# A change to a kernel

A Trainium2 kernel in raw Bass. Each change is traced through the code before it is run; then its result is given, and at the end why.

## The inputs

From the reference program:

~~~python
D_MODEL = 1024
BATCH = 1
SEQ = 512
DEPTH = 1
DEC_BATCH = 8
DEC_SEQ = 1
PAST_LEN = 4096
PAGE_SIZE = 128
N_META = 16
RWKV_WIDTH = D_MODEL // 2
RWKV_HEAD_DIM = 64
RWKV_HEADS = RWKV_WIDTH // RWKV_HEAD_DIM
DECAY_LORA = 64
AAA_LORA = 64
GATE_LORA = 128
SHIFT_WIDTH = 3 * RWKV_WIDTH + DECAY_LORA + AAA_LORA + GATE_LORA
LNX_EPS = 64e-5
RET_WIDTH = D_MODEL // 2
RET_HEADS = 4
RET_KEY_DIM = RET_WIDTH // RET_HEADS
RET_VAL_DIM = RET_WIDTH // RET_HEADS
RET_CHUNK = 128
ROPE_BASE = 10000.0
IN_WIDTH = SHIFT_WIDTH + 4 * RET_WIDTH + 2 * D_MODEL
N_GROUPS = 4
EXPERTS_PER_GROUP = 4
N_EXPERTS = N_GROUPS * EXPERTS_PER_GROUP
TOP_K = 2
EXPERT_FF = 256
RMS_EPS = 1e-6
kernel_name = "rwkv7_retention_hier_moe_step"
F32 = jnp.float32
_drawn_inputs = setup_inputs
def setup_inputs(seed: int = 0) -> dict:
    key = jax.random.key(seed)
    ks = jax.random.split(key, 40)
    n = lambda i, shape, s: jax.random.normal(ks[i], shape, F32) * s
    L = DEPTH
    return {
        'x_prompt': n(0, (BATCH, SEQ, D_MODEL), 1.0),
        'x_sample': n(1, (DEC_BATCH, DEC_SEQ, D_MODEL), 1.0),
        'state_wkv': n(2, (L, DEC_BATCH, RWKV_HEADS, RWKV_HEAD_DIM, RWKV_HEAD_DIM), 1.0),
        'state_shift': n(3, (L, DEC_BATCH, SHIFT_WIDTH), 1.0),
        'state_ret': n(4, (L, DEC_BATCH, RET_HEADS, RET_KEY_DIM, RET_VAL_DIM), 0.5),
        'meta_tokens': n(5, (N_META, D_MODEL), 1.0),
        'norm1_g': 1.0 + n(6, (L, D_MODEL), 0.05),
        'w_in': n(7, (L, D_MODEL, IN_WIDTH), D_MODEL ** -0.5),
        'shift_mu': jax.random.uniform(ks[8], (L, SHIFT_WIDTH), F32),
        'decay_w0': jax.random.uniform(ks[9], (L, RWKV_WIDTH), F32, -6.0, 1.0),
        'decay_up': n(10, (L, DECAY_LORA, RWKV_WIDTH), 0.1),
        'aaa_a0': n(11, (L, RWKV_WIDTH), 0.1),
        'aaa_up': n(12, (L, AAA_LORA, RWKV_WIDTH), 0.5 * AAA_LORA ** -0.5),
        'gate_up': n(13, (L, GATE_LORA, RWKV_WIDTH), GATE_LORA ** -0.5),
        'k_k': 0.85 + n(14, (L, RWKV_WIDTH), 0.05),
        'k_a': 1.0 + n(15, (L, RWKV_WIDTH), 0.05),
        'r_k': n(16, (L, RWKV_HEADS, RWKV_HEAD_DIM), 0.1),
        'lnx_w': 1.0 + n(17, (L, RWKV_WIDTH), 0.05),
        'lnx_b': n(18, (L, RWKV_WIDTH), 0.01),
        'w_branch_a': n(19, (L, RWKV_WIDTH, D_MODEL), RWKV_WIDTH ** -0.5),
        'w_branch_b': n(20, (L, RET_WIDTH, D_MODEL), RET_WIDTH ** -0.5),
        'w_out': n(21, (L, D_MODEL, D_MODEL), D_MODEL ** -0.5),
        'norm2_g': 1.0 + n(22, (L, D_MODEL), 0.05),
        'router_group_w': n(23, (L, D_MODEL, N_GROUPS), D_MODEL ** -0.5),
        'router_group_b': n(24, (L, N_GROUPS), 0.01),
        'router_expert_w': n(25, (L, D_MODEL, N_EXPERTS), D_MODEL ** -0.5),
        'router_expert_b': n(26, (L, N_EXPERTS), 0.01),
        'expert_w_gate': n(27, (L, N_EXPERTS, D_MODEL, EXPERT_FF), D_MODEL ** -0.5),
        'expert_w_up': n(28, (L, N_EXPERTS, D_MODEL, EXPERT_FF), D_MODEL ** -0.5),
        'expert_w_down': n(29, (L, N_EXPERTS, EXPERT_FF, D_MODEL), EXPERT_FF ** -0.5),
        'final_norm_g': 1.0 + n(30, (D_MODEL,), 0.05),
    }
def setup_inputs(seed=0):
    import zlib
    import numpy as np
    out = dict(_drawn_inputs(seed))
    spreads = {}
    factors = {'lnx_b': 5.41, 'router_group_b': 7.312, 'router_expert_b': 8.0}
    for name, (base, spread) in spreads.items():
        noise = np.random.default_rng([zlib.crc32(name.encode()), seed]).standard_normal(out[name].shape)
        drawn = base * np.exp(spread * noise) if base else spread * noise
        out[name] = jnp.asarray(drawn.astype(out[name].dtype))
    for name, factor in factors.items():
        out[name] = (out[name] * factor).astype(out[name].dtype)
    return out
~~~

## The kernel

This version passes the check below. Parts that the changes do not touch are left out, as marked.

~~~python
import math
from contextlib import ExitStack
import numpy as np
import concourse.bass as bass
from concourse import mybir
F32 = mybir.dt.float32
I32 = mybir.dt.int32
BF16 = mybir.dt.bfloat16
ALU = mybir.AluOpType
ACT = mybir.ActivationFunctionType
AX = mybir.AxisListType
P = 128
D = 1024
KD = D // P
META, SEQ, NB = 16, 512, 8
TP = META + SEQ
T = TP + NB
# ... lines 18 to 30 left out
TT = (T + P - 1) // P
# ... lines 32 to 34 left out
NPASS = NE * CAP // P
NWE = 6
UNUSED = 4096
LATE = 3
# ... lines 39 to 121 left out
def order():
# ... lines 123 to 220 left out
    def norms(g):
# ... lines 222 to 304 left out
def hybrid_step(nc, I, O):
    with ExitStack() as ctx:
        E = ctx.enter_context
        sem_names = set()
        def sem(name):
            assert name not in sem_names
            sem_names.add(name)
            return E(nc.semaphore(name))
        NARENA = 51840
        arena = E(nc.sbuf_tensor("arena", [P, NARENA], F32))
        top = [0]
        def at(n, *dims, start=None):
            if start is None:
                start = top[0]
                top[0] += n
            assert start + n <= NARENA, (start, n)
            a = arena[:, start:start + n]
            if len(dims) == 2:
                return a.rearrange("p (a b) -> p a b", a=dims[0])
            if len(dims) == 3:
                return a.rearrange("p (a b c) -> p a b c", a=dims[0], b=dims[1])
            if len(dims) == 4:
                return a.rearrange("p (a b c d) -> p a b c d", a=dims[0], b=dims[1], c=dims[2])
            return a
# ... lines 329 to 340 left out
        base = top[0]
# ... lines 342 to 354 left out
        top[0] = base
# ... lines 356 to 371 left out
        top[0] = raw0
# ... lines 373 to 393 left out
        top[0] = max(top[0], raw0 + 4096 + 6144)
# ... lines 395 to 399 left out
        lnx_eps = at(1)
        dummy = at(1)
# ... lines 402 to 414 left out
        ident, bones, ones, perm = cc("ident"), cc("bones"), cc("ones"), cc("perm")
        psum = E(nc.psum_tensor("psum", [P, 4096], F32))
        def bank(b, n=512, rows=P):
            return psum[0:rows, 512 * b:512 * b + n]
# ... lines 419 to 487 left out
        def job_ps(step, n=HT, rows=P):
            return bank(SLOT[step][0], n, rows)
# ... lines 490 to 507 left out
        def bc(a, n):
            return a.unsqueeze(len(a.shape)).broadcast_to(list(a.shape) + [n])
        def pairs(a):
            return a.unsqueeze(1).broadcast_to([a.shape[0], NP] + list(a.shape[1:]))
        a0, a1, u_gone = base + KD * KD * P, base + KD * KD * P + 6144, vec_end + 6144
        we = [at(6144, start=x) for x in (a0, a1, base, mg0, vec_end, raw0 + 4096)]
        assert a0 + 6144 * 2 <= raw0 + 4096 and raw0 + 4096 + 6144 <= mg0
        w_gu = [x[:, 0:4096].rearrange("p (k f) -> p k f", k=KD) for x in we]
        w_dn = [x[:, 4096:6144].rearrange("p (f d) -> p f d", f=2) for x in we]
        x2t = at(TT * D, TT, D, start=raw0 + 4096)
        xf = at(TT * D, TT, D, start=vec_end)
        late = at(LATE * D, LATE, D, start=raw0 + 4096)
        top[0] = a1 + 6144
# ... lines 521 to 523 left out
        assert top[0] <= raw0 + 4096
        yo = at(2 * D, 2, D, start=base + 6144)
        assert base + 6144 + 2 * D <= a0
        fin = [yo[:, 0, :], yo[:, 1, :], at(D, start=vec_end + TT * D)]
        assert (TT + 1) * D <= 6144
        junk = at(D, start=mg0 + 6144)
        assert mg0 + 6144 + D <= mg0 + 2 * KD * T
        top[0] = mg0 + 6144 + D
# ... lines 532 to 548 left out
        assert top[0] <= mg0 + 2 * KD * T
        top[0] = u_gone
        g_row = at(D)
        ug0 = top[0]
# ... lines 553 to 558 stand in the diff
        quad = at(20)
        bias = at(20)
        lg = at(TT * 20, TT, 20)
        ll = at(NS * 4, NS, 4)
        gt = at(NS * 16, NS, 4, 4)
        eq = at(NS * 16, NS, 4, 4)
        mx = at(NS)
        ssq = at(TT)
# ... lines 567 to 573 stand in the diff
        onehot = E(nc.sbuf_tensor("onehot", [P, 2, TT, P], BF16))
        to_pass = E(nc.sbuf_tensor("to_pass", [P, 2 * TT, 2, NPASS], BF16))
        w_pass = E(nc.sbuf_tensor("w_pass", [P, 2 * TT, 3, NPASS], BF16))
# ... lines 577 to 580 left out
        eps2 = E(nc.sbuf_tensor("eps2", [P, 1], F32))
        fs = E(nc.sbuf_tensor("fs", [P, TT + LATE + 1], F32))
        rs = E(nc.sbuf_tensor("rs", [P, TT + LATE], F32))
        u2_dram = nc.dram_tensor("u2_rows", [T, D], F32, kind="Internal").ap()
        x2_dram = nc.dram_tensor("x2_rows", [T, D], F32, kind="Internal").ap()
# ... lines 586 to 589 left out
        d_ld = sem("d_ld")
# ... lines 591 to 607 left out
        def rows_of(t):
            return LASTT if t == TT - 1 else P
        def u2_rows(t):
            return (yo if t // 2 == 1 else u2b)[0:rows_of(t), t % 2, :]
        def load_gu(eng, i):
            eng.dma_start(we[i % NWE][:, 0:4096], I["w_gu"][expert_at(i)]).then_inc(s_we[i % NWE], 16)
        def load_dn(eng, i):
            eng.dma_start(we[i % NWE][:, 4096:6144], I["w_dn"][expert_at(i)]).then_inc(s_wd[i % NWE], 16)
# ... lines 616 to 618 left out
        def route(dve, v, run, tt):
            dve.wait_ge(d_rt, 2)
            run(v.reciprocal(rstd[:, 2:TT], rstd[:, 2:TT]), d_rc)
            dve.wait_ge(d_lg, 1)
            for t in range(TT):
                n = rows_of(t)
                run(v.scalar_tensor_tensor(lg[0:n, t, :], bank(6, 512, n)[:, 20 * t:20 * t + 20], rstd[0:n, t:t + 1],
                                           bias[0:n], ALU.mult, ALU.add))
            run(v.tensor_copy(ll[:, 0:TT, :], lg[:, :, 0:4]))
            run(v.tensor_copy(ll[:, TT:NS, :].rearrange("p (t g) e -> p t (g e)", t=TT), lg[:, :, 4:20]))
            run(v.tensor_reduce(mx, ll, AX.X, ALU.max))
            me = bc(ll, 4)
# ... lines 631 to 633 left out
            tt(ll, ll, bc(mx, 4), ALU.subtract, s=d_ll)
            tt(eq, eq, cc("tie", 4, 4).unsqueeze(1).broadcast_to([P, NS, 4, 4]))
            tt(gt, gt, eq, ALU.add)
            run(v.tensor_reduce(rank, gt, AX.X, ALU.add))
            run(v.tensor_scalar(ga, rank[:, 0:TT, :], 0.5, None, ALU.is_lt))
            tt(ga, ga, bc(cc("valid"), 4))
            gax = bc(ga.rearrange("p t g -> p (t g)"), 4)
            for i in range(2):
                fv = ff[:, i].rearrange("p t (g e) -> p (t g) e", g=NG)
                run(v.scalar_tensor_tensor(fv, rank[:, TT:NS, :], float(i), gax, ALU.is_equal, ALU.mult))
            tt(selb[:, :, :], ff[:, 0], ff[:, 1], ALU.add, s=d_sel)
            tt(tq, ff, cc("code").unsqueeze(1).unsqueeze(1).broadcast_to([P, 2, TT, NE]))
            run(v.tensor_reduce(first, tq, AX.X, ALU.add))
# ... lines 647 to 649 left out
            run(v.tensor_reduce(place, tq, AX.X, ALU.add))
            run(v.tensor_reduce(cnt[:, 0:1], bank(7)[:, NE * TT:NE * TT + NE], AX.X, ALU.max))
            tt(cnt[:, 1:ROUNDS], cnt[:, 0:1].broadcast_to([P, ROUNDS - 1]), cc("more"), ALU.is_gt)
            run(v.tensor_reduce(cnt[:, 6:7], cnt[:, 1:ROUNDS], AX.X, ALU.add))
            run(v.tensor_scalar(n_rounds[:, :], cnt[:, 6:7], 1.0, None, ALU.add), d_n)
# ... lines 655 to 657 left out
        def _(sp):
            def half_of_x(hf):
                for k in range(0, KD, 2):
                    sp.dma_start(u[:, k:k + 2, cols(hf)], I["x"][:, k:k + 2, cols(hf)]).then_inc(s_x[hf][k // 2], 16)
            half_of_x(0)
            half_of_x(1)
            sp.dma_start(con[:, 0:NFIRST], I["con"][:, 0:NFIRST]).then_inc(s_load, 16)
            sp.dma_start(vec, I["vec"]).then_inc(s_load, 16)
            def tables():
                for dst, src in ((con[:, NFIRST + P:NKEEP], I["con"][:, NFIRST + P:NKEEP]), (con1, I["con"][:, NKEEP:NCON]), (shs, I["sh0"]), (up_wa, I["up_wa"]),
                                 (up_g, I["up_g"])):
                    sp.dma_start(dst, src).then_inc(s_load2, 16)
            def weights(i):
# ... lines 671 to 675 left out
                sp.dma_start(wt[:, i % NW, 0:nk, :], I["w_" + KINDS[kind]][m]).then_inc(s_w[i % NW], 16)
            for i in range(len(WTILES)):
                if i == 2:
                    tables()
                if i == NW:
                    sp.dma_start(s_new, I["rets0"]).then_inc(s_rets, 16)
                if i == 14 + NW:
                    sp.wait_ge(s_sn, RH)
                    sp.wait_ge(s_roq, RH)
                    sp.dma_start(O["rets"], s_new).then_inc(s_out, 16)
                if i == 15 + NW:
                    for h in range(RH):
                        job_read(sp, ("j_rst", h))
                    sp.dma_start(O["retp"], ret_st).then_inc(s_out, 16)
                if i == 16 + 8:
                    sp.wait_ge(s_ph, 1)
                    sp.dma_start(ws, I["wkv0"]).then_inc(s_sld, 16)
                weights(i)
                if i == WIDX[("j_bb", 7, 0)] + NW:
                    job_done(sp, ("j_bb", 7, 1))
                    sp.dma_start(w_ba[0], I["w_ba"][0:4].rearrange("m p k c -> p m k c")).then_inc(s_ba[0], 16)
            sp.wait_ge(s_st, NCH + 1)
            sp.wait_ge(s_ps, 2 * NCH)
            sp.dma_start(w_ba[1], I["w_ba"][4:8].rearrange("m p k c -> p m k c")).then_inc(s_ba[1], 16)
            sp.dma_start(O["wkvp"], st[:, NCH % 2]).then_inc(s_out, 16)
            sp.wait_ge(s_raw, SHIFT_TILES)
            sp.dma_start(O["shift"], sh).then_inc(s_out, 16)
            sp.wait_ge(s_ws, NP)
            sp.dma_start(O["wkvs"], ws).then_inc(s_out, 16)
            sp.wait_ge(s_ys, NP)
            for i in range(2):
                m = slice(4 * i, 4 * i + 4)
                sp.dma_start(w_out[:, m], I["w_out"][m].rearrange("m p k c -> p m k c")).then_inc(s_wo[i], 16)
                if i == 0:
                    for q in range(2):
                        job_done(sp, ("j_proj", GA0 + 7, q))
                    sp.dma_start(u, I["x"]).then_inc(s_xr, 16)
                    for dst, src in ((wr[:, :, 0:20], I["w_r"]), (bias, I["b_r"])):
                        sp.dma_start(dst, src).then_inc(d_ld, 16)
            sp.wait_ge(s_out, 16 * 5)
# ... lines 716 to 721 stand in the diff
                sp.wait_ge(d_xc, t + 1)
                sp.dma_start(x2_dram[t * P:t * P + rows_of(t), :], x2t[0:rows_of(t), t, :]).then_inc(d_x2w, 16)
            def u2_out(t):
                sp.wait_ge(d_u2, t + 1)
                sp.dma_start(u2_dram[t * P:t * P + rows_of(t), :], u2_rows(t)).then_inc(d_u2w[t % 2], 16)
# ... lines 727 to 735 left out
        def _(pe):
# ... lines 737 to 759 left out
            for step in STEPS:
# ... lines 761 to 781 left out
                elif kind in ("j_vt", "j_kt", "j_t4"):
# ... lines 783 to 787 left out
                    else:
                        pe.wait_ge(s_kq, ROPES.index(("j_rope", RH + h, 1)) + 1)
# ... lines 790 to 809 left out
                elif kind == "rs_b":
                    h = step[1]
                    pe.wait_ge(s_sn, h + 1)
                    pe.wait_ge(s_kq, ROPES.index(("j_rope", h, 1)) + 1)
# ... lines 814 to 823 left out
                elif kind == "j_score":
# ... lines 825 to 827 left out
                    pe.wait_ge(s_kq, ROPES.index(("j_rope", RH + h, 1)) + 1)
# ... lines 829 to 857 left out
                elif kind == "j_lora":
# ... lines 859 to 861 left out
                    rows = {"w": slice(0, 64), "a": slice(64, P), "g": slice(0, P)}[k]
# ... lines 863 to 1114 left out
        def _(act):
            own = [0]
            def run(ins, s=None):
                if s is None:
                    own[0] += 1
                    ins.then_inc(s_act, 1)
                    act.wait_ge(s_act, own[0])
                else:
                    ins.then_inc(s, 1)
# ... lines 1124 to 1127 left out
            for step in STEPS:
# ... lines 1129 to 1184 left out
                elif kind == "j_orms":
                    _, h, hf = step
                    job_done(act, step)
                    f(tmp[:, h, cols(hf)], job_ps(step), ACT.Sqrt, scale=1.0 / P, bias=eps, s=free)
                elif kind == "lora_in":
# ... lines 1190 to 1192 left out
                    f(gd, gd, ACT.Sigmoid, s=s_lin)
                elif kind == "j_lora":
# ... lines 1195 to 1198 left out
                    else:
                        f((ly if k == "w" else b_f)[:, p, cols(hf)], job_ps(step), ACT.Sigmoid,
                          bias=vv("w0" if k == "w" else "a0", p), s=free)
                elif kind == "j_kkn":
                    job_done(act, step)
                    f(tmp[:, step[1], cols(step[2])], job_ps(step), ACT.Sqrt, s=free)
                elif kind == "wk_e":
# ... lines 1206 to 1214 left out
                    f(ep[:, c % 2, :, 1:w + 1], ly[:, :, t0:t0 + w], ACT.Exp, scale=-DECAY, s=s_e)
                    f(en[:, :, 0:w], ly[:, :, t0:t0 + w], ACT.Exp, scale=DECAY, s=s_e)
                    if c == 0:
                        f(wsmp, ly[:, :, TP:T], ACT.Exp, scale=-DECAY, s=s_sw)
# ... lines 1219 to 1245 left out
                elif kind == "j_mean":
                    job_read(act, step)
                    f(un(tmp, step[1]), un(ly, step[1]), ACT.Square, s=s_vsd)
                elif kind == "j_var":
                    job_done(act, step)
                    n0, _, c0, c1 = VAR[step[1]]
                    if step[1] == 2:
                        f(un(tmp, n0), job_ps(step, NP * (c1 - c0)).rearrange("t (p k) -> t p k", p=NP), ACT.Sqrt,
                          scale=1.0 / 64, bias=lnx_eps, s=free)
                    else:
                        f(tmp[:, 0, c0:c1], job_ps(step, c1 - c0), ACT.Sqrt, scale=1.0 / 64, bias=lnx_eps, s=free)
                elif kind == "x2":
                    act.wait_ge(s_out, 16 * 5)
                    act.wait_ge(d_x, 1)
# ... lines 1260 to 1266 stand in the diff
                        f(junk, x2t[:, t, :], ACT.Square, accum_out=ssq[:, t:t + 1], s=d_ss)
                        act.wait_ge(d_ss, t + 1)
                    f(rstd[:, 0:2], ssq[:, 0:2], ACT.Sqrt, scale=1.0 / D, bias=eps2[:, :], s=d_rt)
                    act.wait_ge(d_rc, 1)
                    for t in range(2):
                        f(u2_rows(t), x2t[:, t, :], ACT.Copy, scale=rstd[:, t:t + 1], s=d_u2)
                elif kind == "route":
# ... lines 1274 to 1276 left out
                    for t in range(2, TT):
                        act.wait_ge(d_x, 2 if t < TT - 1 else 3)
                        n = rows_of(t)
                        f(junk[0:n], src[t - 2], ACT.Square, accum_out=ssq[0:n, t:t + 1], s=d_ss)
                        act.wait_ge(d_ss, t + 1)
                    f(rstd[:, 2:TT], ssq[:, 2:TT], ACT.Sqrt, scale=1.0 / D, bias=eps2[:, :], s=d_rt)
                    act.wait_ge(d_rc, 2)
                    act.wait_ge(d_u2w[0], 16)
                    for t in range(2, TT):
                        n = rows_of(t)
                        f(u2_rows(t), src[t - 2], ACT.Copy, scale=rstd[0:n, t:t + 1], s=d_u2)
                    for t in range(2, TT):
                        n = rows_of(t)
# ... lines 1290 to 1293 left out
        def _(dve):
# ... lines 1295 to 1297 left out
            def run(ins, s=None):
                s = s_dve if s is None else s
                counts[s.name] = counts.get(s.name, 0) + 1
                ins.then_inc(s, 1)
                if s.name in alone:
                    dve.wait_ge(s, counts[s.name])
# ... lines 1304 to 1306 left out
            def tt(out, a, b, op=ALU.mult, s=None):
# ... lines 1308 to 1315 left out
            run(v.memset(lnx_eps, LNX_EPS))
            nsig = 0
            for step in STEPS:
# ... lines 1319 to 1325 left out
                elif kind == "j_norm":
# ... lines 1327 to 1330 left out
                    run(v.reciprocal(tmp[:, 1, cols(hf)], tmp[:, 0, cols(hf)]))
                    for k in range(KD):
                        x = u[:, k, cols(hf)]
                        stt(x, x, vv("norm1_g", k), tmp[:, 1, cols(hf)], ALU.mult, ALU.mult, s=s_u)
# ... lines 1335 to 1530 left out
                elif kind in ("sm_a", "j_sk", "sm_b", "j_sv", "sm_c", "sm_y", "j_sy", "sm_d"):
# ... lines 1532 to 1554 left out
                    elif kind == "sm_d":
                        job_read(dve, ("j_sy", p))
                        run(v.tensor_reduce(ly[:, p, TP:T], a2, AX.X, ALU.add), s_ys)
                    else:
                        ps = job_ps(step, 512).rearrange("k (b v) -> k b v", b=NB)
# ... lines 1560 to 1566 left out
                elif kind == "j_mean":
                    n = step[1]
                    job_done(dve, step)
                    stt(un(ly, n), un_ps(kind, n), -1.0 / 64, un(ly, n), ALU.mult, ALU.add, s=free)
                elif kind == "ln_r":
# ... lines 1572 to 1575 left out
                    if g == 2:
                        run(v.reciprocal(un(tmp, n0), un(tmp, n0)))
                    else:
                        x = tmp[:, 0, c0 + i * (c1 - c0) // 2:c0 + (i + 1) * (c1 - c0) // 2]
                        run(v.reciprocal(x, x), s_rc if i else None)
                elif kind == "j_bc":
# ... lines 1582 to 1584 left out
                    for p in range(p0, p1):
                        y = ly[:, p, c0:c1]
                        run(v.scalar_tensor_tensor(y, y, vv("lnw", p), un_ps(kind, n)[:, p - p0, :], ALU.mult, ALU.mult),
                            free if p == p1 - 1 else None)
                elif kind in ("ln_w", "ln_b"):
# ... lines 1590 to 1593 left out
                    for q in [p] if n < 6 else range(p, p1):
                        x, y = tmp[:, q, c0:c1], ly[:, q, c0:c1]
                        if kind == "ln_w":
                            stt(y, y, vv("lnw", q), x, ALU.mult, ALU.mult)
# ... lines 1598 to 1617 left out
                elif kind == "rt_in":
                    run(v.memset(eps2[:, :], EPS))
                    run(v.tensor_scalar(lost[:, :], cc("valid"), -4096.0, 4096.0, ALU.mult, ALU.add))
                    run(v.memset(ssq, 1.0))
                    run(v.memset(lg, 0.0))
# ... lines 1623 to 1632 stand in the diff
                elif kind == "x2":
                    dve.wait_ge(d_rt, 1)
                    run(v.reciprocal(rstd[:, 0:2], rstd[:, 0:2]), d_rc)
# ... lines 1636 to 1660 left out
        z_add = [sem(f"z_add{j}") for j in range(LATE)]
        z_half = sem("z_half")
        q_dh = sem("q_dh")
        z_hs = sem("z_hs")
        z_hb = sem("z_hb")
# ... lines 1666 to 1672 stand in the diff
        z_y = sem("z_y")
        z_out = [sem(f"z_out{i}") for i in range(2)]
        BLOCK = 32
        EVERY = 16 * NPASS // 2
        ADDS = [16 * len(range(q, NPASS - LATE, 2)) for q in range(2)]
        SUMS = NPASS - LATE
        def blocks(e):
            x = [(P * e + BLOCK * c) // CAP for c in range(P // BLOCK)]
            if x[0] == x[1] and x[2] == x[3]:
# ... lines 1682 to 1687 stand in the diff
            return 16 * len(range(b, NE, NWE))
        assert LATE == 3
        def hht(e):
# ... lines 1691 to 1694 left out
        with nc.Fori(0, rounds) as r:
            def at_least(eng, s, per, n):
                assert n > 0
                eng.wait_ge(s, r * per + n)
            with nc.Block() as block:
                @block.sync
                def _(sp):
# ... lines 1702 to 1714 left out
                            at_least(sp, q_dn, NPASS, last_pass(i - 1 - NWE) + 1)
                            load_dn(sp, i - 1)
                    for q in range(2):
# ... lines 1718 to 1730 stand in the diff
                    at_least(sp, z_back, 16 * LATE, 16 * LATE)
                    sp.nop(nofuse=True)
                    at_least(sp, z_out[0], 48, 48)
                    at_least(sp, z_out[1], 32, 32)
# ... lines 1735 to 1739 left out
                def _(pool):
                    def then(s, per, n):
                        at_least(pool, s, per, n)
                        pool.nop(nofuse=True)
# ... lines 1744 to 1749 left out
                    then(q_id, 1, 1)
                    for e in range(2):
                        gather(e)
                    for e in range(2):
                        then(q_tr, NPASS, e + 1)
                        gather(e + 2)
                    pool.wait_ge(d_x2w, 16 * TT)
                    for e in range(NPASS):
                        if e + 4 < NPASS:
                            then(q_tr, NPASS, e + 3)
# ... lines 1760 to 1762 left out
                        then(q_yo, SUMS, e + 1)
                        pool.indirect_dma_start(x2_dram, bass.IndirectOffsetOnAxis(ap=ids[:, e:e + 1], axis=0),
                                                yo[:, e % 2, :], None, bounds_check=T - 1, oob_is_err=False,
# ... lines 1766 to 1771 stand in the diff
                                                bass.IndirectOffsetOnAxis(ap=ids[:, e:e + 1], axis=0),
                                                bounds_check=T - 1, oob_is_err=False).then_inc(z_in, 16)
                    then(z_in, 16 * LATE, 16 * LATE)
                    for t in range(TT):
                        then(z_x[t], 16, 16)
                    def back(j):
                        if j == LATE - 1:
                            then(z_half, 1, 1)
                        then(z_add[j], 1, 1)
                        e = FIRST_LATE + j
# ... lines 1782 to 1793 stand in the diff
                @block.tensor
                def _(pe):
                    mm = nc.tensor.matmul
                    def to_channels(e):
# ... lines 1798 to 1800 left out
                        for k in range(KD):
                            last = nc.tensor.transpose(psum[:, P * k:P * (k + 1)], ug[:, e % 2, P * k:P * (k + 1)], ident)
# ... lines 1803 to 1826 left out
                    def hidden_in(e):
# ... lines 1828 to 1830 left out
                        for f in range(2):
                            last = nc.tensor.transpose(bank(4)[:, P * f:P * f + P], hh[:, P * f:P * f + P], ident)
# ... lines 1833 to 1862 left out
                    for i in range(NPASS):
# ... lines 1864 to 1870 left out
                        if 0 < i < NPASS - 2:
                            down(i - 1)
                        if i == NPASS - 3:
# ... lines 1874 to 1879 stand in the diff
                def _(act):
                    a = nc.scalar.activation
                    def gate(i):
# ... lines 1883 to 1885 left out
                        a(sig, bank(2 + i % 2, FF), ACT.Sigmoid).then_inc(q_sig, 1)
                    def hidden_out(e):
                        at_least(act, q_ht, NPASS, e + 1)
                        if e == NPASS - 1:
                            at_least(act, q_dn, NPASS, e - 1)
                        a(hht(e).rearrange("p f t -> p (f t)"), bank(4, 256), ACT.Copy).then_inc(q_hte, 1)
                    def rows_out(e):
                        at_least(act, q_dn, NPASS, e + 1)
                        if e == 0:
                            at_least(act, q_ws, 1, 1)
                        if e >= 2:
# ... lines 1897 to 1950 stand in the diff
                    a(junk[:, 512:1024], x[:, 512:1024], ACT.Square, scale=D ** -0.5,
                      accum_out=fs[:, TT + LATE - 1:TT + LATE]).then_inc(z_ss, 1)
                    at_least(act, z_hb, 1, 1)
                    at_least(act, z_ss, TT + LATE, TT + LATE)
                    a(rs[:, TT + LATE - 1:TT + LATE], fs[:, TT + LATE - 1:TT + LATE], ACT.Sqrt,
                      bias=fs[:, TT + LATE:TT + LATE + 1]).then_inc(z_rt, 1)
                @block.vector
                def _(dve):
# ... lines 1959 to 1961 left out
                    def rows_in(e):
                        at_least(dve, q_tr, NPASS, e + 1)
                        tt(ue[:, e % 2], psum[:, 0:1024].rearrange("p (k t) -> p k t", k=KD),
                           bc(vec[:, o2:o2 + KD], P), ALU.mult, q_ue)
                    steps = [0]
                    def run(ins):
                        steps[0] += 1
                        ins.then_inc(q_dv, 1)
                        at_least(dve, q_dv, NDV, steps[0])
                    def mul(out, x, y):
                        run(v.tensor_tensor(out, x, y, ALU.mult))
# ... lines 1973 to 1976 left out
                    run(v.tensor_scalar(off, place, CAP - 0.5, 4096.0, ALU.is_ge, ALU.mult))
                    run(v.tensor_tensor(d_f, d_f, off, ALU.add))
                    run(v.tensor_tensor(ge, bc(d_f, NPASS + 1), edges, ALU.is_ge))
                    run(v.tensor_reduce(row, ge[:, :, :, 1:NPASS], AX.X, ALU.add))
                    run(v.scalar_tensor_tensor(row, row, -float(P), d_f, ALU.mult, ALU.add))
                    run(v.tensor_tensor(is_pass, ge[:, :, :, 0:NPASS], ge[:, :, :, 1:NPASS + 1], ALU.subtract))
                    for i in range(2):
                        tt(onehot[:, i], cc("slot").unsqueeze(1).broadcast_to([P, TT, P]), bc(row[:, i], P),
                           ALU.is_equal, q_oh)
                        if i == 0:
                            tt(to_pass[:, :, :, :], flat.unsqueeze(2).broadcast_to([P, 2 * TT, 2, NPASS]),
                               bc(cc("split", 2 * TT, 2), NPASS), ALU.mult, q_tp)
                    at_least(dve, q_pid, 1, 1)
                    run(v.tensor_copy(slot_in, bank(5, 2 * NPASS).rearrange("p (a n) -> p a n", a=2)))
                    run(v.scalar_tensor_tensor(id_f, slot_in[:, 1, :], float(P), slot_in[:, 0, :], ALU.mult, ALU.add))
                    v.tensor_scalar(ids[:, :], id_f, float(UNUSED), None, ALU.add).then_inc(q_id, 1)
                    run(v.scalar_tensor_tensor(place, off, -2.0, place, ALU.mult, ALU.add))
                    run(v.tensor_scalar(place, place, 8192.0 - CAP, None, ALU.add))
                    dve.wait_ge(d_ex, 1)
                    run(v.tensor_reduce(sm[:, 0:TT], ex[:, 0:TT, :], AX.X, ALU.add))
                    run(v.tensor_scalar(sel, rank[:, TT:NS, :], 1.5, None, ALU.is_lt))
                    mul(exs, ex[:, TT:NS, :], sel)
                    run(v.tensor_reduce(sm[:, TT:NS], exs, AX.X, ALU.add))
                    run(v.reciprocal(sm, sm))
                    mul(gw, ga, bc(sm[:, 0:TT], 4))
                    mul(exs, exs, bc(sm[:, TT:NS], 4))
                    mul(wts.rearrange("p t (g e) -> p (t g) e", g=NG), exs, bc(gw.rearrange("p t g -> p (t g)"), 4))
                    mul(tq, ff, wts.unsqueeze(1).broadcast_to([P, 2, TT, NE]))
                    run(v.tensor_reduce(c_w, tq, AX.X, ALU.add))
# ... lines 2006 to 2011 left out
                    tt(w_pass[:, :, :, :], flat.unsqueeze(2).broadcast_to([P, 2 * TT, 3, NPASS]), bc(c_b[:, :, :], NPASS),
                       ALU.mult, q_wp)
                    def hidden(e):
                        at_least(dve, q_sig, NPASS, e + 1)
                        if e:
                            at_least(dve, q_ht, NPASS, e)
                        b = bank(2 + e % 2)
# ... lines 2019 to 2034 stand in the diff
                        o = 512 * down_bank(e)
                        v.scalar_tensor_tensor(late[:, j, :], psum[:, o:o + 1024], w_s[:, e:e + 1], late[:, j, :], ALU.mult,
                                               ALU.add).then_inc(z_add[j], 1)
                    for i in range(NPASS - 1):
# ... lines 2039 to 2041 left out
                        if i == 0:
                            at_least(dve, q_wsp, 1, 1)
                            v.tensor_reduce(w_s, bank(5)[:, 3 * NPASS:6 * NPASS].rearrange("p (a n) -> p n a", a=3),
                                            AX.X, ALU.add).then_inc(q_ws, 1)
                        if i < NPASS - 2:
                            rows_in(i + 1)
                    assert steps[0] == NDV, steps[0]
                    normed(0)
                    normed(1)
                    hidden(NPASS - 1)
                    at_least(dve, z_in, 16 * LATE, 16 * LATE)
# ... lines 2053 to 2060 stand in the diff
                        v.scalar_tensor_tensor(x, bank(6 + q), w_s[:, NPASS - 1:NPASS], x, ALU.mult,
                                               ALU.add).then_inc(z_add[LATE - 1] if q else z_half, 1)
# ... lines 2063 to 2070 stand in the diff
    xs = np.concatenate([x["meta_tokens"], x["x_prompt"][0], x["x_sample"][:, 0]], 0)
    out["x"] = c(xs.T.reshape(KD, P, T).transpose(1, 0, 2))
    out["con"] = constants()
# ... lines 2074 to 2078 left out
    def tiles(w):
        return c(w.reshape(w.shape[0] // P, P, w.shape[1] // P, P).transpose(2, 1, 0, 3))
# ... lines 2081 to 2088 left out
    out["w_dn"] = c(x["expert_w_down"][0].reshape(16, 2, P, D).transpose(0, 2, 1, 3).reshape(16, P, 2048))
    out["w_r"] = c(np.concatenate([x["router_group_w"][0], x["router_expert_w"][0]], 1).reshape(KD, P, 20).transpose(1, 0, 2))
    out["b_r"] = c(np.broadcast_to(np.concatenate([x["router_group_b"][0], x["router_expert_b"][0]]), (P, 20)))
    out["gfrow"] = c(np.broadcast_to(x["final_norm_g"], (P, D)))
# ... lines 2093 to 2102 left out
OUTS = {"y": (T, D), "wkvp": (P, NP, 64), "shift": (P, SHIFT_TILES, 9), "retp": (P, RH, P),
        "wkvs": (P, NP, NB, 64), "rets": (P, RH, NB, P)}
def kernel(**inputs):
# ... lines 2106 to 2109 left out
    ins = {n: nc.dram_tensor(f"in_{n}", a.shape, F32, kind="ExternalInput").ap() for n, a in arrays.items()}
# ... lines 2111 to 2115 left out
    return (y[None, META:TP], y[TP:T, None], o["wkvp"], o["shiftp"], o["retp"], o["wkvs"], o["shifts"], o["rets"])
~~~

## The check

Each version is built for the chip and then run in the instruction-level simulator with its race detector on. The run must end, and the outputs must be finite and agree with the reference within bounds. A version can fail by a data race, a semaphore race, a deadlock, NaN or inf, wrong values, a read of memory that it has not written, or a refusal by the build. The simulator fills memory that was never written with NaN and refuses most reads of bytes that still belong to an earlier tile.

## Change 1, to the kernel above

~~~diff
--- before.py
+++ after.py
@@ -553,6 +553,9 @@
         ug = at(2 * D, 2, D)
         ue = at(2 * D, 2, KD, P)
         assert top[0] <= base
+        blk = at(P)
+        g_smp = at(D // 16)
+        assert top[0] <= base
         top[0] = ug0
         wr = at(KD * 32, KD, 32)
         logt = at(T)
@@ -567,7 +570,7 @@
         rstd = at(TT)
         cnt = at(8)
         u2b = at(2 * D, 2, D)
-        assert top[0] <= base, top[0] - base
+        assert top[0] <= ug0 + 4 * D
         oneb = E(nc.sbuf_tensor("oneb", [P, P], BF16))
         trib = E(nc.sbuf_tensor("trib", [P, P], BF16))
         selb = E(nc.sbuf_tensor("selb", [P, TT, NE], BF16))
@@ -716,6 +719,7 @@
             for hf in range(2):
                 job_read(sp, ("j_ba", 7, hf))
             sp.dma_start(g_row, I["gfrow"]).then_inc(d_ld, 16)
+            sp.dma_start(g_smp, I["gfrow"][0:NB].rearrange("b (q c) -> (b q) c", q=16)).then_inc(d_ld, 16)
             for i in range(2):
                 load_expert(sp, i)
             def x2_out(t):
@@ -1260,7 +1264,7 @@
                     for t in range(2):
                         f(x2t[:, t, :], psum[:, 1024 * (t + 1):1024 * (t + 2)], s=d_xc)
                     act.wait_ge(d_lt, 1)
-                    act.wait_ge(d_ld, 48)
+                    act.wait_ge(d_ld, 64)
                     f(logt[:, cols(0)], bank(6, HT), s=d_ltc)
                     act.wait_ge(d_xc, 2)
                     for t in range(2):
@@ -1623,10 +1627,13 @@
                     run(v.memset(cnt, 0.0))
                     run(v.tensor_copy(trib[:, :], cc("tri")))
                     run(v.tensor_copy(oneb[:, :], ones))
-                    dve.wait_ge(d_ld, 48)
+                    dve.wait_ge(d_ld, 64)
                     o2 = VEC["norm2_g"]
                     run(v.memset(wr[:, :, 20:32], 0.0))
                     tt(quad, ident[:, 0:20], ident[:, 32:52], ALU.add)
+                    run(v.tensor_reduce(cnt, ident.rearrange("p (a b) -> p a b", a=NB), AX.X, ALU.add))
+                    run(v.tensor_copy(blk.rearrange("p (a b) -> p a b", a=NB), bc(cnt, P // NB)))
+                    run(v.memset(cnt, 0.0))
                     for i in range(2, 4):
                         tt(quad, quad, ident[:, 32 * i:32 * i + 20], ALU.add)
                     tt(wr[:, :, 0:20], wr[:, :, 0:20], bc(vec[:, o2:o2 + KD], 20), s=d_wr)
@@ -1666,7 +1673,7 @@
         z_back = sem("z_back")
         z_late = [sem(f"z_late{j}") for j in range(LATE)]
         z_x = [sem(f"z_x{t}") for t in range(TT)]
-        z_sq = sem("z_sq")
+        z_smp = sem("z_smp")
         z_ss = sem("z_ss")
         z_rt = sem("z_rt")
         z_rc = sem("z_rc")
@@ -1682,6 +1689,14 @@
                 return [(slice(64 * c, 64 * c + 64), x[2 * c]) for c in range(2)]
             return [(slice(BLOCK * c, BLOCK * c + BLOCK), x[c]) for c in range(P // BLOCK)]
         FIRST_LATE = NPASS - LATE
+        SQUARED = [0, 1, 4, 2, 3, TT, TT + 1, TT + 2]
+        NORMED = [0, 1, 2, 3, 4, TT, TT + 1, TT + 2]
+        def bulk(t):
+            return xf[:, t, :] if t < TT - 1 else xf[:, t, 0:D // 16]
+        def bulk_rows(rows, t):
+            if t < TT - 1:
+                return rows[META + t * P:META + (t + 1) * P, :]
+            return rows[TP:T, :].rearrange("b (q c) -> (b q) c", q=16)
         def last_pass(i):
             return (CAP * (i + 1) - 1) // P
         def loads_of(b):
@@ -1718,13 +1733,11 @@
                         at_least(sp, q_yd[q], ADDS[q], ADDS[q])
                         sp.nop(nofuse=True)
                     for t in range(TT):
-                        n = rows_of(t)
-                        sp.dma_start(xf[0:n, t, :], x2_dram[t * P:t * P + n, :]).then_inc(z_x[t], 16)
+                        sp.dma_start(bulk(t), bulk_rows(x2_dram, t)).then_inc(z_x[t], 16)
                     for t in range(TT):
-                        at_least(sp, z_y, TT + LATE, t + 1)
+                        at_least(sp, z_y, TT + LATE, NORMED.index(t) + 1)
                         sp.nop(nofuse=True)
-                        n = rows_of(t)
-                        sp.dma_start(O["y"][t * P:t * P + n, :], xf[0:n, t, :]).then_inc(z_out[t % 2], 16)
+                        sp.dma_start(bulk_rows(O["y"], t), bulk(t)).then_inc(z_out[t % 2], 16)
                     for j in range(LATE):
                         at_least(sp, z_late[j], 16, 16)
                     sp.nop(nofuse=True)
@@ -1766,6 +1779,7 @@
                                                 compute_op=ALU.add).then_inc(q_yd[e % 2], 16)
                     for q in range(2):
                         then(q_yd[q], ADDS[q], ADDS[q])
+                    then(z_x[1], 16, 16)
                     for j in range(LATE):
                         e = FIRST_LATE + j
                         pool.indirect_dma_start(late[:, j, :], None, x2_dram,
@@ -1782,12 +1796,14 @@
                         pool.indirect_dma_start(x2_dram, bass.IndirectOffsetOnAxis(ap=ids[:, e:e + 1], axis=0),
                                                 late[:, j, :], None, bounds_check=T - 1,
                                                 oob_is_err=False).then_inc(z_back, 16)
-                    for j in range(LATE):
+                    for j in range(LATE - 1):
                         back(j)
                     then(z_out[0], 48, 48)
                     then(z_out[1], 32, 32)
                     for j in range(LATE):
-                        then(z_y, TT + LATE, TT + j + 1)
+                        if j == 1:
+                            back(LATE - 1)
+                        then(z_y, TT + LATE, NORMED.index(TT + j) + 1)
                         e = FIRST_LATE + j
                         pool.indirect_dma_start(O["y"], bass.IndirectOffsetOnAxis(ap=ids[:, e:e + 1], axis=0), fin[j], None,
                                                 bounds_check=T - 1, oob_is_err=False).then_inc(z_late[j], 16)
@@ -1874,6 +1890,8 @@
                             to_channels(NPASS - 1)
                     down(NPASS - 3)
                     hidden_in(NPASS - 1)
+                    at_least(pe, z_ss, TT + LATE, SQUARED.index(TT - 1) + 1)
+                    mm(bank(5)[:, 6 * NPASS:6 * NPASS + 1], blk, fs[:, TT - 1:TT], start=True, stop=True).then_inc(z_smp, 1)
                     down(NPASS - 2)
                     down(NPASS - 1)
                 @block.scalar
@@ -1897,54 +1915,55 @@
                             at_least(act, q_yd[e % 2], ADDS[e % 2], 16 * (e // 2))
                         o = 512 * down_bank(e)
                         a(yo[:, e % 2, :], psum[:, o:o + 1024], ACT.Copy, scale=w_s[:, e:e + 1]).then_inc(q_yo, 1)
-                    squares = [0]
+                    squares = []
                     def square(t):
-                        x = xf[0:rows_of(t), t, :] if t < TT else late[:, t - TT, :]
-                        n = x.shape[0]
+                        x = bulk(t) if t < TT else late[:, t - TT, :]
                         if t < TT:
                             at_least(act, z_x[t], 16, 16)
                         else:
                             at_least(act, z_add[t - TT], 1, 1)
-                        if squares[0]:
-                            at_least(act, z_ss, TT + LATE, squares[0])
-                        a(junk[0:n], x, ACT.Square, scale=D ** -0.5, accum_out=fs[0:n, t:t + 1]).then_inc(z_ss, 1)
-                        squares[0] += 1
-                    roots = [0]
+                        if squares:
+                            at_least(act, z_ss, TT + LATE, len(squares))
+                        a(junk[:, 0:x.shape[1]], x, ACT.Square, scale=D ** -0.5, accum_out=fs[:, t:t + 1]).then_inc(z_ss, 1)
+                        squares.append(t)
+                        assert squares == SQUARED[:len(squares)]
+                    roots = []
                     def root(t):
-                        n = rows_of(t) if t < TT else P
-                        roots[0] += 1
-                        at_least(act, z_ss, TT + LATE, roots[0])
-                        a(rs[0:n, t:t + 1], fs[0:n, t:t + 1], ACT.Sqrt, bias=eps2[0:n, :]).then_inc(z_rt, 1)
+                        roots.append(t)
+                        assert roots == NORMED[:len(roots)]
+                        if t == TT - 1:
+                            at_least(act, z_smp, 1, 1)
+                        else:
+                            at_least(act, z_ss, TT + LATE, SQUARED.index(t) + 1)
+                        a(rs[:, t:t + 1], bank(5)[:, 6 * NPASS:6 * NPASS + 1] if t == TT - 1 else fs[:, t:t + 1], ACT.Sqrt,
+                          bias=eps2[:, :]).then_inc(z_rt, 1)
                     for i in range(NPASS - 2):
                         gate(i)
                         if i:
                             hidden_out(i - 1)
                             rows_out(i - 1)
-                    tables = [0]
-                    def table(fn):
-                        if tables[0]:
-                            at_least(act, z_sq, 3, tables[0])
-                        a(dummy, eps2[:, :], fn).then_inc(z_sq, 1)
-                        tables[0] += 1
                     gate(NPASS - 2)
                     hidden_out(NPASS - 3)
-                    table(ACT.Sqrt)
+                    a(dummy, eps2[:, :], ACT.Sqrt)
                     for t in range(2):
                         square(t)
                         root(t)
-                    table(ACT.Sigmoid)
+                    a(lnx_eps, eps2[:, :], ACT.Sigmoid)
                     gate(NPASS - 1)
                     hidden_out(NPASS - 2)
-                    table(ACT.Sqrt)
+                    square(4)
                     square(2)
+                    hidden_out(NPASS - 1)
                     root(2)
-                    hidden_out(NPASS - 1)
-                    for t in range(3, TT + 2):
+                    square(3)
+                    root(3)
+                    root(4)
+                    for t in range(TT, TT + LATE - 1):
                         square(t)
                         root(t)
                     x = late[:, LATE - 1, :]
                     at_least(act, z_half, 1, 1)
-                    at_least(act, z_ss, TT + LATE, squares[0])
+                    at_least(act, z_ss, TT + LATE, len(squares))
                     a(junk[:, 0:512], x[:, 0:512], ACT.Square, scale=D ** -0.5,
                       accum_out=fs[:, TT + LATE:TT + LATE + 1]).then_inc(z_hs, 1)
                     at_least(act, z_add[LATE - 1], 1, 1)
@@ -2019,16 +2038,17 @@
                         tt(hh, b[:, 0:FF], sig, ALU.mult, q_h1)
                         at_least(dve, q_h1, NPASS, e + 1)
                         tt(hh, b[:, FF:2 * FF], hh, ALU.mult, q_h)
-                    norms = [0]
+                    norms = []
                     def normed(t):
-                        norms[0] += 1
-                        x = xf[0:rows_of(t), t, :] if t < TT else late[:, t - TT, :]
+                        norms.append(t)
+                        assert norms == NORMED[:len(norms)]
+                        x = bulk(t) if t < TT else late[:, t - TT, :]
                         y = x if t < TT else fin[t - TT]
-                        n = x.shape[0]
-                        at_least(dve, z_rt, TT + LATE, norms[0])
-                        v.reciprocal(rs[0:n, t:t + 1], rs[0:n, t:t + 1]).then_inc(z_rc, 1)
-                        at_least(dve, z_rc, TT + LATE, norms[0])
-                        v.scalar_tensor_tensor(y, x, rs[0:n, t:t + 1], g_row[0:n, :], ALU.mult, ALU.mult).then_inc(z_y, 1)
+                        at_least(dve, z_rt, TT + LATE, len(norms))
+                        v.reciprocal(rs[:, t:t + 1], rs[:, t:t + 1]).then_inc(z_rc, 1)
+                        at_least(dve, z_rc, TT + LATE, len(norms))
+                        v.scalar_tensor_tensor(y, x, rs[:, t:t + 1], g_smp if t == TT - 1 else g_row, ALU.mult,
+                                               ALU.mult).then_inc(z_y, 1)
                     def summed(j):
                         e = FIRST_LATE + j
                         at_least(dve, q_dn, NPASS, e + 1)
@@ -2053,8 +2073,10 @@
                     summed(0)
                     normed(2)
                     normed(3)
+                    normed(4)
+                    normed(TT)
                     summed(1)
-                    normed(4)
+                    normed(TT + 1)
                     for q in range(2):
                         x = late[:, LATE - 1, 512 * q:512 * q + 512]
                         at_least(dve, q_dn if q else q_dh, NPASS if q else 1, NPASS if q else 1)
@@ -2063,8 +2085,7 @@
                     at_least(dve, z_hs, 1, 1)
                     v.tensor_scalar(fs[:, TT + LATE:TT + LATE + 1], fs[:, TT + LATE:TT + LATE + 1], EPS, None,
                                     ALU.add).then_inc(z_hb, 1)
-                    for t in range(TT, TT + LATE):
-                        normed(t)
+                    normed(TT + LATE - 1)
 def host_inputs(x):
     c = np.ascontiguousarray
     out = {}
~~~

### Trace

1. The hunks in order.
 - Arena: `blk` (128 words) and `g_smp` (64 words) after `ug`/`ue`; the router scratch is now bounded by `ug0 + 4 * D`.
 - SP: a fourth DMA on `d_ld`; the ACT and DVE waits go from 48 to 64.
 - `rt_in`: builds `blk` through `cnt`.
 - Semaphores: `z_sq` becomes `z_smp`. New lists `SQUARED`, `NORMED`; helpers `bulk`, `bulk_rows`.
 - SP in the loop: `xf` loads and `y` stores use shifted rows.
 - Pool: waits `z_x[1]`; `back(2)` moves later.
 - PE: one matmul into bank 5, column `6 * NPASS`.
 - ACT: squares and roots reordered; table-switch activations lose their semaphore.
 - DVE: `normed` and `summed` reordered.

2. Space. With TT=5, T=536, NS=TT+4*TT=25, the scratch from `ug0` is wr 256, logt 536, quad 20, bias 20, lg 100, ll 100, gt 400, eq 400, mx 25, ssq 5, rstd 5, cnt 8, u2b 2048. The sum is 3923 words, or 15692 bytes, against 4096 words (16384 bytes). The new assert holds and `blk` at `ug0+4096` is clear of the scratch. The other bound, `ug0 + 4096 + 192 <= base`, depends on the layout in left-out lines 329 to 340 and cannot be formed.

3. Are `blk` and `g_smp` written over live data? `g_smp` is loaded on SP after the same `job_read(sp, ("j_ba", 7, hf))` waits as `g_row`. `blk` is written after `dve.wait_ge(d_ld, 64)`, which needs that DMA complete, so it too follows those jobs. Which earlier buffer held these words is in left-out lines. Inside the loop `ug` and `ue` end at `ug0+4096`, `we[4]` ends at `u_gone`, and `yo` starts above `base`; nothing printed overwrites the two.

4. `d_ld` arithmetic: w_r, b_r, gfrow and g_smp give 4*16=64. Both printed waits ask for the full 64. The Trainium skill's DMA page says only the full count means all data landed, and 64 is the full count here.

5. `blk` values. `ident` seen as [P, 8, 16], reduced over X, gives cnt[p,a]=1 where p//16==a, shape [P,8], matching `at(8)`. The copy broadcasts to [P,8,16], so blk[p,m]=1 when p and m share a block of 16. `cnt` is then zeroed again. Does each step see the last? `run` waits on its own semaphore for those in `alone`; that list is left out, but neighbouring chains such as the `quad` accumulation rely on it identically and need it for their numbers. `d_wr` is signalled after all this, ahead of the router matmuls, so PE's later use of `blk` follows.

6. Rows. t=0 loads rows 16..143, t=1 144..271, t=3 400..527; TP=528, so the four tiles cover exactly META..TP. t=4 loads rows 528..535 as (b q) c: 8*16=128 partitions of 64 columns. DRAM stride for b is 1024=16*64, so the merged dimension is uniform. `g_smp` takes the same view of `gfrow`, giving partition b*16+q the gains q*64..q*64+63. Rows 0..15 of `O["y"]` are no longer stored in bulk; the printed return uses `y[None, META:TP]` and `y[TP:T, None]` only. Whether the runner also inspects the raw tensor is in left-out lines 2111 to 2115.

7. Sample norm. `square(4)` writes fs[:,4] on all 128 partitions with scale 1/sqrt(D) over 64 columns. The matmul sums 16 such partials per block: mean square over 1024. Operands are fp32 SBUF [128,128] and [128,1], output one PSUM column. `root(4)` reads it with ScalarE, legal, and adds eps by bias. Values agree with the reference.

8. Bank 5. Printed uses are columns 0..2*NPASS (ids) and 3*NPASS..6*NPASS (weights), so column 6*NPASS is outside both. `start=True` clears bits, not data, and those groups are finished. Is DVE's read of bank 5 ordered before the PE write? PE waits `z_ss` 3; ACT reaches `square(4)` after `rows_out(0)`, which waited `q_ws`, signalled by that read. ACT's read waits `z_smp`. `down_bank` is left out; nothing printed places a down result in bank 5.

9. ACT counts. Squares run 0,1,4,2,3,5,6, then the halved 7, matching `SQUARED`. Root waits on `z_ss`: root(0) 1, root(1) 2, root(2) 4, root(3) 5, root(5) 6, root(6) 7; root(4) waits z_smp 1. Roots run 0..6, then the explicit one for column 7: `z_rt` reaches 8. The half-square waits 7 squares before reusing junk. PE's wait is index(4)+1=3, after squares 0,1,4.

10. Can PE's new wait deadlock? PE stands after `down(NPASS-3)` and `hidden_in(NPASS-1)`. ACT must do `gate(NPASS-1)`, `hidden_out(NPASS-2)`, `square(4)`; these need the earlier gate and transpose work and `z_x[4]`. SP loads `xf` after `q_yd`, i.e. passes up to NPASS-4, all put out by the loop's last `rows_out`. `hidden_out(NPASS-1)` wants `q_dn` at NPASS-2, met by `down(NPASS-3)`, before PE's new wait. `hidden(NPASS-1)` on DVE follows normed(0), normed(1), which need only the first two roots. No cycle.

11. DVE and Pool. DVE: summed(0), normed 2,3,4,5, summed(1), normed(6), last sums, normed(7). normed(5) needs root(5), square(5), z_add[0] from summed(0); normed(6) needs z_add[1] from summed(1). Pool: back(0), back(1), then z_out 48 (t=0,2,4) and 32 (t=1,3), needing normed(4) only. Then z_y 6 and scatter; back(2) on z_half and z_add[2]; z_y 7, z_y 8. The DVE work never waits on these scatters. `O["y"]` scatter follows all bulk stores, `back` follows all `z_x`, so DRAM order holds. `then(z_x[1])` waits on an SP load that needs nothing from the late gathers.

12. Removed `z_sq`. Previously `dummy` was written three times and needed ordering. Now `dummy` and `lnx_eps` are written once each per round, to different words. `lnx_eps` was read by `j_var` on the same engine, whose results were consumed long before the loop. ScalarE is strict FIFO; across rounds later ACT completions have been waited on. Nothing reads either word afterwards, and `eps2` was filled in `rt_in`.

13. Every printed count and order closes. The riskiest new access is the block matmul of `fs` into bank 5, closed by PE's wait on `z_ss` 3 and `at_least(act, z_smp, 1, 1)`. Remaining doubt sits in unseen layout: the `base` bound, `down_bank`, the raw rows 0..15. The forecast is a pass.

Verdict before the run: it passes the check (chance of passing: 80 in 100).

### Result

The version passed the check. It also gave the right result on a Trainium2 chip.

## Why change 1 passed

A near version failed with a semaphore race:

~~~text
SemaphoreRace: DVE (I-7502) waits for semaphore $191 d_ld >= 48, which can be met by SP (I-198) (incremented it to 16), SP (I-199) (incremented it to 32), SP (I-204) (incremented it to 48) and also by SP (I-199) (incremented it to 32), SP (I-204) (incremented it to 48), SP (I-205) (incremented it to 64): on hardware the wait may pass after either.
~~~

From that version to this one:

~~~diff
--- before.py
+++ after.py
@@ -1265,5 +1265,5 @@
                         f(x2t[:, t, :], psum[:, 1024 * (t + 1):1024 * (t + 2)], s=d_xc)
                     act.wait_ge(d_lt, 1)
-                    act.wait_ge(d_ld, 48)
+                    act.wait_ge(d_ld, 64)
                     f(logt[:, cols(0)], bank(6, HT), s=d_ltc)
                     act.wait_ge(d_xc, 2)
@@ -1628,5 +1628,5 @@
                     run(v.tensor_copy(trib[:, :], cc("tri")))
                     run(v.tensor_copy(oneb[:, :], ones))
-                    dve.wait_ge(d_ld, 48)
+                    dve.wait_ge(d_ld, 64)
                     o2 = VEC["norm2_g"]
                     run(v.memset(wr[:, :, 20:32], 0.0))
~~~

The change adds a fourth DMA on one semaphore: `sp.dma_start(g_smp, ...).then_inc(d_ld, 16)` joins the loads of `wr`, `bias` and `g_row`. Four times 16 is 64. The lines that keep it right are `act.wait_ge(d_ld, 64)` and `dve.wait_ge(d_ld, 64)`.

The near version differs only in those two waits, left at 48. Its message says that DVE's wait can be met by I-198, I-199 and I-204, or by I-199, I-204 and I-205. So a wait for 48 does not identify which loads have landed. By the issue order, I-198 is likely the `wr` load, which DVE reads soon after the wait in `tt(wr[:, :, 0:20], wr[:, :, 0:20], ...)`. The message names only the DVE wait; ACT's identical wait at 48 has the same arithmetic, but no message names it.

The rule comes from the message and from the Trainium skill. DMAs issued from one engine with no wait between them need not complete in order, and increments of DMAs sharing a semaphore can fill a lower count. Only the total of everything issued proves that all have landed. In the kernel before the change three DMAs made exactly 48, so its waits asked for the full total. At 64 all four must have finished, and no other set of these increments reaches it.

The trace in hindsight. Step 4 decided it: it recounts w_r, b_r, gfrow and g_smp as 4*16=64 and matches both printed waits to that total, with the rule that only the full count proves landing. Step 13 names the block matmul as riskiest instead, though its closing lines hold.

Left-out lines carried step 2 (the bound against `base`), step 3 (what held the words of `blk` and `g_smp` before), step 5 (`alone`), step 6 (the raw rows 0..15) and step 8 (`down_bank`). The pass settles the `base` bound, since the assert held, and that rows 0..15 are not missed by the check. It also speaks for the ordering that step 5 assumed.

To carry over. When a DMA is added to a semaphore that other DMAs already share, raise each wait that follows it to the new total, unless the added DMA is ordered after that wait or after the completion of the loads that the wait counts, because otherwise the old total can now be reached with one of the earlier loads still in flight.
